# A change to a kernel

A Trainium2 kernel in raw Bass. Each change is traced through the code before it is run; then its result is given, and at the end why.

## The inputs

From the reference program:

~~~python
D_MODEL = 1024
BATCH = 1
SEQ = 512
DEPTH = 1
D_MIX = D_MODEL
M_HEADS = 4
M_HEAD_DIM = 128
D_MLSTM = M_HEADS * M_HEAD_DIM
D_GMLP = D_MIX - D_MLSTM
G_GROUPS = 4
G_DIM = D_GMLP // G_GROUPS
CHUNK = 128
CONV_K = 4
N_EXPERTS = 32
TOP_K = 4
D_FF = D_MODEL
SWIGLU_LIMIT = 7.0
SWIGLU_ALPHA = 1.702
MOE_BLOCK = 128
EPS = 1e-6
PROJ_SIZES = (D_MLSTM, D_MLSTM, D_MLSTM, D_MLSTM, M_HEADS, M_HEADS, D_GMLP, D_GMLP)
D_PROJ = sum(PROJ_SIZES)
kernel_name = "hybrid_mlstm_gmlp_moe"
_drawn_inputs = setup_inputs
def setup_inputs(seed: int = 0) -> dict:
    key = jax.random.key(seed)
    ks = jax.random.split(key, 24)
    nrm = lambda k, shape, s: jax.random.normal(k, shape, jnp.float32) * s
    L = DEPTH
    return {
        "x": nrm(ks[0], (BATCH, SEQ, D_MODEL), 1.0),
        "norm1_gain": 1.0 + nrm(ks[1], (L, D_MODEL), 0.05),
        "w_in": nrm(ks[2], (L, D_MODEL, D_PROJ), D_MODEL ** -0.5),
        "conv_qk": nrm(ks[3], (L, CONV_K, 2 * D_MLSTM), CONV_K ** -0.5),
        "b_igate": nrm(ks[4], (L, M_HEADS), 0.1),
        "b_fgate": jnp.linspace(3.0, 6.0, M_HEADS, dtype=jnp.float32)[None] + nrm(ks[5], (L, M_HEADS), 0.1),
        "mlstm_norm_gain": 1.0 + nrm(ks[6], (L, M_HEADS, M_HEAD_DIM), 0.05),
        "gmlp_ln_gain": 1.0 + nrm(ks[7], (L, D_GMLP), 0.05),
        "w_spatial": nrm(ks[8], (L, G_GROUPS, CHUNK, CHUNK), CHUNK ** -0.5),
        "b_spatial": 1.0 + nrm(ks[9], (L, G_GROUPS, CHUNK), 0.1),
        "gmlp_out_gain": 1.0 + nrm(ks[10], (L, D_GMLP), 0.05),
        "w_out": nrm(ks[11], (L, D_MIX, D_MODEL), D_MIX ** -0.5),
        "norm2_gain": 1.0 + nrm(ks[12], (L, D_MODEL), 0.05),
        "w_router": nrm(ks[13], (L, D_MODEL, N_EXPERTS), D_MODEL ** -0.5),
        "b_router": nrm(ks[14], (L, N_EXPERTS), 0.01),
        "w_up": nrm(ks[15], (L, N_EXPERTS, D_MODEL, 2 * D_FF), D_MODEL ** -0.5),
        "b_up": nrm(ks[16], (L, N_EXPERTS, 2 * D_FF), 0.02),
        "w_down": nrm(ks[17], (L, N_EXPERTS, D_FF, D_MODEL), D_FF ** -0.5),
        "b_down": nrm(ks[18], (L, N_EXPERTS, D_MODEL), 0.02),
        "final_gain": 1.0 + nrm(ks[19], (D_MODEL,), 0.05),
    }
def setup_inputs(seed=0):
    import zlib
    import numpy as np
    out = dict(_drawn_inputs(seed))
    spreads = {}
    factors = {'b_igate': 64.0, 'b_up': 6.246, 'b_down': 7.218}
    for name, (base, spread) in spreads.items():
        noise = np.random.default_rng([zlib.crc32(name.encode()), seed]).standard_normal(out[name].shape)
        drawn = base * np.exp(spread * noise) if base else spread * noise
        out[name] = __import__('jax').numpy.asarray(drawn.astype(out[name].dtype))
    for name, factor in factors.items():
        out[name] = (out[name] * factor).astype(out[name].dtype)
    return out
~~~

## The kernel

This version passes the check below. Parts that the changes do not touch are left out, as marked.

~~~python
import concourse.bass as bass
from concourse import mybir
from contextlib import ExitStack
f32 = mybir.dt.float32
i32 = mybir.dt.int32
u32 = mybir.dt.uint32
ALU = mybir.AluOpType
ACT = mybir.ActivationFunctionType
AXX = mybir.AxisListType.X
P = 128
T = 512
D = 1024
NT = T // P
NK = D // P
H = 4
HD = 128
DH = H * HD
NE = 32
# ... lines 19 to 27 left out
def hybrid_layer(nc, x, norm1_gain, w_in, conv_qk, b_igate, b_fgate, mlstm_norm_gain, gmlp_ln_gain,
# ... lines 29 to 31 left out
    with ctx:
# ... lines 33 to 47 left out
        ident = sb("ident", [P, P])
# ... lines 49 to 68 left out
        vaug = m(NT * H * 129).rearrange("p (c h d) -> p c h d", c=NT, h=H)
        wspT = m(DH)
        lng = m(DH)
# ... lines 72 to 74 left out
        gf = m(32).rearrange("p (c n) -> p c n", c=NT)
        gtmp = m(16).rearrange("p (c h) -> p c h", c=NT)
        lf = m(16)
        rtok = m(16)
        tq = m(64).rearrange("p (q c h) -> p q c h", q=4, c=NT)
# ... lines 80 to 86 stand in the diff
        logits = R[:, 7680:7808].rearrange("p (c n) -> p c n", c=NT)
        qkT = R[:, 8216:12312].rearrange("p (f t) -> p f t", f=8)
        osig = R[:, 12312:14360].rearrange("p (c n) -> p c n", c=NT)
        sigtmp = R[:, 12312:13336].rearrange("p (b n) -> p b n", b=2)
        ug = R[:, 14360:16408].rearrange("p (c n) -> p c n", c=NT)
        vg = R[:, 16408:18456].rearrange("p (c n) -> p c n", c=NT)
        G = R[:, 18456:24576]
# ... lines 94 to 99 left out
        AT = G[:, 0:1024].rearrange("p (b n) -> p b n", b=2)
        ND = G[:, 1024:1540].rearrange("p (h d) -> p h d", h=H)
        Cst = G[:, 1540:2056].rearrange("p (h d) -> p h d", h=H)
        hnT = G[:, 2572:4620].rearrange("p (b k t) -> p b k t", b=2, k=NK)
        negM = G[0:H, 4620:5132].rearrange("p (c t) -> p c t", c=NT)
        wr = G[:, 5136:5392].rearrange("p (k n) -> p k n", k=NK)
        rb = G[:, 5392:5424]
        wg = G[:, 5424:5488].rearrange("p (k n) -> p k n", k=NK)
        sel = G[0:H, 5608:6120].rearrange("p (h t) -> p h t", h=H)
        grp = [W[0][:, 4096 * i:4096 * (i + 1)].rearrange("p (k n) -> p k n", k=NK) for i in range(6)]
        QG, KG, VG, VGG, UG, OG = 4, 5, 0, 1, 2, 3
# ... lines 111 to 118 stand in the diff
        rows_src = ug[0:60, 1, 0:P]
        st_f = W[0][:, 9216:9220]
        off[0] = 8216
        def r(n):
            off[0] += n
            return R[:, off[0] - n:off[0]]
# ... lines 125 to 153 left out
        B = [ctx.enter_context(nc.psum_tensor(f"B{i}", [P, 512], f32)) for i in range(8)]
        s_tile = sems("s_tile", NT)
        s_rows, s_wg, s_small, s_late = sem("s_rows"), sem("s_wg"), sem("s_small"), sem("s_late")
        s_grp = sems("s_grp", 6)
        s_wo, s_xres = sem("s_wo"), sem("s_xres")
# ... lines 159 to 162 left out
        s_btok, s_rtok, s_rbT, s_q, s_tq, s_tqe = (sem("s_btok"), sem("s_rtok"), sem("s_rbT"), sem("s_q"),
                                                  sem("s_tq"), sem("s_tqe"))
        s_proj, s_pev = sem("s_proj"), sem("s_pev")
        s_conv, s_sig, s_qk = sem("s_conv"), sem("s_sig"), sem("s_qk")
        s_vnm, s_vsq, s_vh = sem("s_vnm"), sem("s_vsq"), sem("s_vh")
        s_wspT, s_wspe, s_wspm = sem("s_wspT"), sem("s_wspe"), sem("s_wspm")
        s_sp, s_hg, s_hsq, s_hgr = sem("s_sp"), sem("s_hg"), sem("s_hsq"), sem("s_hgr")
        s_nm, s_s, s_k = sem("s_nm"), sem("s_s"), sem("s_k")
        s_at, s_e, s_wt, s_kw = sem("s_at"), sem("s_e"), sem("s_wt"), sem("s_kw")
        s_p, s_nd = sem("s_p"), sem("s_nd")
        s_xc, s_lsq, s_hm = sem("s_xc"), sem("s_lsq"), sem("s_hm")
        s_hT, s_hTe, s_out, s_h, s_h2, s_hs = (sem("s_hT"), sem("s_hTe"), sem("s_out"), sem("s_h"), sem("s_h2"),
                                              sem("s_hs"))
        s_nT, s_nTe, s_lg, s_lge = sem("s_nT"), sem("s_nTe"), sem("s_lg"), sem("s_lge")
        s_rowst = sems("s_rowst", NT)
        s_trash = sem("s_trash")
        s_z = sem("s_z")
        s_rc, s_v8, s_ex = sem("s_rc"), sem("s_v8"), sem("s_ex")
        s_mk, s_cnt, s_nbb, s_bb, s_ug, s_tabs, s_tab = (sem("s_mk"), sem("s_cnt"), sem("s_nbb"), sem("s_bb"),
                                                                sem("s_ug"), sem("s_tabs"), sem("s_tab"))
        s_w = [[sems(f"s_w{par}_{third}_", 4) for third in range(3)] for par in range(2)]
        s_bias = sems("s_bias", 2)
        s_eused, s_bused = sem("s_eused"), sem("s_bused")
        m_xg, m_xp, m_xT = sem("m_xg"), sem("m_xp"), sem("m_xT")
# ... lines 187 to 193 left out
        s_xr, s_vr, s_hsr, s_lr, s_hr = sem("s_xr"), sem("s_vr"), sem("s_hsr"), sem("s_lr"), sem("s_hr")
# ... lines 195 to 204 left out
        def load_up(eng, par, h, e, part):
            g, ks = part // 2, slice(4 * (part % 2), 4 * (part % 2) + 4)
            src = w_up[0, e].rearrange("e (k p) (g h c) -> (e p) g h k c", p=P, g=2, h=2)
            eng.dma_start(up_half(par, h)[:, ks, g, :], src[:, g, h, ks]).then_inc(s_w[par][h][part], 16)
        def load_down(eng, par, e, part):
            ks = slice(2 * part, 2 * part + 2)
            src = w_down[0, e].rearrange("e (k p) n -> (e p) k n", p=P)
            eng.dma_start(down(par)[:, ks, :], src[:, ks]).then_inc(s_w[par][2][part], 16)
        NPART = 4
        AHEAD = 3
        def load_all(eng, par, h_or_down, e):
            for part in range(NPART):
                load_down(eng, par, e, part) if h_or_down == 2 else load_up(eng, par, h_or_down, e, part)
# ... lines 218 to 224 left out
                              dn[j:j + 1].broadcast_to([BT, QC])).then_inc(s_bias[par], 16)
        NBIAS = 2 * H * 16
        block = ctx.enter_context(nc.Block())
        @block.sync
# ... lines 229 to 243 stand in the diff
                sp.dma_start(hres[rows, :].rearrange("(p j) n -> p (j n)", j=H), xres[:, c, :]).then_inc(s_rowst[c], 16)
                sp.dma_start(hsrow[rows, :].rearrange("(p j) n -> p (j n)", j=H), HS[:, c % 2, :])\
# ... lines 246 to 265 stand in the diff
                    sp.wait_ge(s_eused, 2 * i + (par - 1))
                    e = bass.ts(2 * i + par, 1)
                    for n in range(3 * NPART):
                        third, part = divmod(n, NPART)
                        if n >= AHEAD:
                            t, q = divmod(n - AHEAD, NPART)
                            sp.wait_ge(s_w[par][t][q], 16 * i + 16)
                        load_down(sp, par, e, part) if third == 2 else load_up(sp, par, third, e, part)
                    load_bias(sp, par, e)
            sp.wait_ge(s_eused, NE - 1)
            sp.dma_start(W[0][:, 4096:5120], final_gain.rearrange("(a n) -> a n", a=1).broadcast_to([P, D]))\
                .then_inc(s_late, 16)
            sp.wait_ge(f_ready, 1)
# ... lines 279 to 282 left out
            for c in range(NT):
                sp.wait_ge(f_y, c + 1)
                sp.dma_start(out[0, P * c:P * (c + 1), :], W[0][:, D * c:D * (c + 1)]).then_inc(f_out, 16)
            sp.wait_ge(f_out, 16 * NT)
        @block.gpsimd
        def _(pool):
# ... lines 289 to 299 left out
            link(pool.memset(sel, 0.0))
            pool.affine_select(out=sel, in_=sel, compare_op=ALU.not_equal, fill=1.0, base=0,
                               pattern=[[-1, H], [0, P]], channel_multiplier=1).then_inc(s_const, 1)
            def rstd(col, n, done):
                link(pool.tensor_scalar(col, col, 1.0 / n, EPS, ALU.mult, ALU.add))
                pool.tensor_tensor(col, col, half[:, 0:col.shape[1]], ALU.pow).then_inc(done, 1)
            for c in range(NT):
                pool.wait_ge(s_xsq, c + 1)
                rstd(st[:, c:c + 1], D, s_xr)
            pool.wait_ge(s_wspe, 1)
# ... lines 310 to 327 stand in the diff
            pool.iota(iota_i, pattern=[[1, NBMAX]], base=0, channel_multiplier=0).then_inc(s_rc, 1)
            pool.iota(tokm_i, pattern=[[P, NT]], base=-T, channel_multiplier=1).then_inc(s_rc, 1)
            pool.iota(part_i[:, 0:1], pattern=[[0, 1]], base=0, channel_multiplier=1).then_inc(s_rc, 1)
            pool.memset(ones, 1.0).then_inc(s_rc, 1)
            pool.memset(zrow, 0.0).then_inc(s_rc, 1)
            link(pool.memset(stri, 1.0))
            pool.affine_select(out=stri, in_=stri, compare_op=ALU.is_gt, fill=0.0, base=0,
                               pattern=[[1, P]], channel_multiplier=-1).then_inc(s_rc, 1)
# ... lines 336 to 343 stand in the diff
            for c in range(NT):
                pool.wait_ge(s_rowst[c], 32)
            pool.wait_ge(s_trash, 32)
            pool.wait_ge(s_tab, 1)
            total = pool.value_load(base_tab[0:1, NE:NE + 1], min_val=NE, max_val=NBMAX - 1)
            def gather(g):
# ... lines 350 to 352 left out
                pool.indirect_dma_start(out=xg, out_offset=None, in_=hsrow,
                                        in_offset=bass.IndirectOffsetOnAxis(ap=idx_g[:, 0:1], axis=0))\
                    .then_inc(m_xg, 16)
            def scatter(g):
# ... lines 357 to 360 left out
                pool.indirect_dma_start(out=hres, out_offset=bass.IndirectOffsetOnAxis(ap=idx_s[:, 0:1], axis=0),
                                        in_=ysb, in_offset=None, compute_op=ALU.add).then_inc(m_sc, 16)
# ... lines 363 to 381 left out
            pool.wait_ge(m_xg, 16 * total + 16)
# ... lines 383 to 388 left out
        def _(act):
# ... lines 390 to 400 left out
            act.dma_start(lng, gmlp_ln_gain.broadcast_to([P, DH])).then_inc(s_small, 16)
            act.dma_start(rb, b_router.broadcast_to([P, NE])).then_inc(s_small, 16)
            act.dma_start(wr, w_router[0].rearrange("(k p) n -> p k n", p=P)).then_inc(s_late, 16)
            act.dma_start(wsp_src, w_spatial[0].rearrange("g t s -> t g s")).then_inc(s_late, 16)
            for c in range(NT):
                act.wait_ge(s_tile[c], 16)
                act.activation(qkT[:, 2 * c:2 * c + 2, :], xin[:, c, :].rearrange("p (a n) -> p a n", a=2), ACT.Square,
                               accum_out=st[:, c:c + 1]).then_inc(s_xsq, 1)
            act.wait_ge(s_gneg, 1)
            link(act.activation(gtmp, gtmp, ACT.Exp))
# ... lines 411 to 417 stand in the diff
                    if f >= 2:
                        act.wait_ge(s_qk, f - 1)
                    act.activation(sigtmp[:, f % 2, :], qkT[:, f, :], ACT.Sigmoid).then_inc(s_sig, 1)
            act.wait_ge(s_conv, 8)
            act.wait_ge(s_qk, 6)
# ... lines 423 to 481 stand in the diff
            total = act.value_load(base_tab[0:1, NE:NE + 1], min_val=NE, max_val=NBMAX - 1)
            with act.Fori(0, total) as g:
                for h in range(2):
                    act.wait_ge(m_gl[h], g + 1)
                    act.activation(sg[h], z[h][:, 0:128], ACT.Sigmoid, scale=ALPHA).then_inc(m_sg[h], 1)
                    act.wait_ge(m_A[h], g + 1)
                    act.activation(aT[h], B[3 + h][:, 0:P], ACT.Copy).then_inc(m_aT[h], 1)
            for c in range(NT):
                act.wait_ge(s_tile[c], 32)
                act.activation(W[0][:, 10240 + D * c:10240 + D * (c + 1)], W[0][:, D * c:D * (c + 1)], ACT.Square,
                               accum_out=st_f[:, c:c + 1]).then_inc(f_sq, 1)
        @block.vector
        def _(dve):
# ... lines 495 to 498 left out
            for c in range(NT):
                dve.wait_ge(s_xr, c + 1)
                V.tensor_scalar(xin[:, c, :], xin[:, c, :], st[:, c:c + 1], None, ALU.mult).then_inc(s_xs, 1)
# ... lines 502 to 522 left out
            def conv(f):
                dve.wait_ge(s_pev, f + 1)
# ... lines 525 to 534 left out
            def silu(f):
                dve.wait_ge(s_sig, f + 1)
                V.scalar_tensor_tensor(qkT[:, f, :], qkT[:, f, :], 1.0 if f < 4 else HD ** -0.5,
                                       sigtmp[:, f % 2, :], ALU.mult, ALU.mult).then_inc(s_qk, 1)
            def gates_rows():
# ... lines 540 to 561 left out
                V.tensor_tensor(Q[:, 3], negM, bT, ALU.subtract).then_inc(s_q, 1)
# ... lines 563 to 569 left out
                    gates_rows()
                conv(f)
                if f >= 1:
                    silu(f - 1)
# ... lines 574 to 592 stand in the diff
                dve.wait_ge(s_hsr, c + 1)
                V.tensor_scalar(hcat[:, c, DH:D], hcat[:, c, DH:D], st[:, 20 + c:21 + c], None, ALU.mult)\
                    .then_inc(s_hgr, 1)
            def exponents(c):
                dve.wait_ge(s_nm, c + 1)
# ... lines 598 to 616 stand in the diff
                    else:
                        if c < NT - 1:
                            V.scalar_tensor_tensor(Cst[:, h, :], Cst[:, h, :], tq[:, 2, c, h:h + 1], b[:, 258:387],
                                                   ALU.mult, ALU.add)
                        link(V.tensor_scalar(ND[:, h, :], b[:, 129:258], tq[:, 0, c, h:h + 1], None, ALU.mult))
                        V.tensor_tensor(ND[:, h, :], ND[:, h, :], b[:, 0:129], ALU.add).then_inc(s_nd, 1)
                dve.wait_ge(s_nd, H * (c + 1))
            def heads_norm(c):
                den, neg = st[:, 28:32], st[:, 32:36]
                hc = hcat[:, c, 0:DH].rearrange("p (h d) -> p h d", h=H)
                link(V.scalar_tensor_tensor(den, ND[:, :, HD], -1.0, ND[:, :, HD], ALU.mult, ALU.max))
                link(V.tensor_tensor(den, den, tq[:, 3, c, :], ALU.max))
                link(V.reciprocal(den, den))
                link(V.tensor_tensor(hc, ND[:, :, 0:HD], den.unsqueeze(2).broadcast_to([P, H, HD]), ALU.mult))
                link(V.tensor_reduce(neg, hc, AXX, ALU.add))
                link(V.tensor_scalar(neg, neg, -1.0 / HD, None, ALU.mult))
                V.tensor_tensor(hc, hc, neg.unsqueeze(2).broadcast_to([P, H, HD]), ALU.add).then_inc(s_xc, 1)
                dve.wait_ge(s_xc, c + 1)
            def heads_gate(c):
                dve.wait_ge(s_lr, c + 1)
                for h in range(H):
                    s = slice(HD * h, HD * (h + 1))
                    ins = V.scalar_tensor_tensor(hcat[:, c, s], hcat[:, c, s], st[:, 24 + h:25 + h], osig[:, c, s],
                                                 ALU.mult, ALU.mult)
                ins.then_inc(s_hm, 1)
# ... lines 642 to 648 stand in the diff
                for n in range(2):
                    dve.wait_ge(s_out, 2 * c + n + 1)
# ... lines 651 to 657 stand in the diff
                    dve.wait_ge(s_rowst[c - 2], 32)
                    dve.wait_ge(s_nT, 2 * (c - 1))
                V.tensor_scalar(HS[:, c % 2, :], xres[:, c, :], st[:, 40 + c:41 + c], None, ALU.mult).then_inc(s_hs, 1)
# ... lines 661 to 690 stand in the diff
                link(V.max(v8[:, c, :], logits[:, c, :]))
                link(V.max_index(i8[:, c, :], v8[:, c, :], logits[:, c, :]))
            V.tensor_tensor(gate, v8[:, :, 0:TOPK], v8[:, :, 0:1].broadcast_to([P, NT, TOPK]), ALU.subtract)\
                .then_inc(s_v8, 1)
# ... lines 695 to 703 left out
            V.tensor_reduce(Mk, OH.rearrange("p c k e -> p c e k"), AXX, ALU.add).then_inc(s_mk, 1)
# ... lines 705 to 714 left out
            V.tensor_scalar(nbb[0:NE, :], ones[0:NE, :], cnt[0:NE, 4:5], None, ALU.mult).then_inc(s_nbb, 1)
# ... lines 716 to 737 left out
            V.tensor_tensor(Gv[:, :, 1, :].rearrange("p (c k) g -> p c k g", c=NT),
                            Gv[:, :, 1, :].rearrange("p (c k) g -> p c k g", c=NT),
                            gate.unsqueeze(3).broadcast_to([P, NT, TOPK, NBMAX]), ALU.mult).then_inc(s_ug, 1)
# ... lines 741 to 746 left out
            def block_steps(g, par):
                bu = bias_up[par].rearrange("p (g h c) -> p g h c", g=2, h=2)
                for h in range(2):
                    dve.wait_ge(m_u[h], g + 1)
                    V.tensor_tensor(z[h].rearrange("p (g c) -> p g c", g=2), B[h][:, 0:256].rearrange("p (g c) -> p g c", g=2),
                                    bu[:, :, h, :], ALU.add).then_inc(m_z[h], 1)
# ... lines 753 to 760 left out
                    V.tensor_tensor(z[h][:, 128:256], z[h][:, 128:256], sg[h], ALU.mult).then_inc(m_act[h], 1)
# ... lines 762 to 764 left out
                V.tensor_tensor(ysb, B[5][:, 0:QC], bias_dn[par], ALU.add).then_inc(m_yb, 1)
                dve.wait_ge(m_yb, g + 1)
                V.tensor_scalar(ysb, ysb, gate_tab[:, bass.ts(g, 1)], None, ALU.mult).then_inc(m_ys, 1)
# ... lines 768 to 782 left out
            dve.wait_ge(s_late, 48)
            for c in range(NT):
                dve.wait_ge(f_r, c + 1)
                tile = W[0][:, D * c:D * (c + 1)]
                V.scalar_tensor_tensor(tile, tile, st_f[:, c:c + 1], W[0][:, 4096:5120], ALU.mult, ALU.mult)\
                    .then_inc(f_y, 1)
        @block.tensor
        def _(pe):
# ... lines 791 to 800 stand in the diff
            pe.wait_ge(s_const, 1)
            pe.wait_ge(s_rows, 96)
            nc.tensor.transpose(B[5][:, 0:60], rows_src, ident[0:60, 0:60]).then_inc(s_rT, 1)
            for c in range(NT):
                pe.wait_ge(s_xs, c + 1)
                for hf in range(2):
                    if c >= 1:
                        pe.wait_ge(s_xTe, 2 * c + hf - 1)
                    for k in range(4):
                        ins = nc.tensor.transpose(B[6 + hf][:, P * k:P * (k + 1)],
# ... lines 811 to 819 left out
            for f in range(8):
                slot, col = (QG, KG)[f // 4], 128 * (f % 4)
                project(f, lambda k: grp[slot][:, k, col:col + 128], lambda k: xnT[:, k, :], slot)
                if f == 1:
                    pe.wait_ge(s_lf, 1)
                    pe.wait_ge(s_const, 4)
                    mm(B[5][:, 0:16], tri, lf, start=True, stop=True).then_inc(s_btok, 1)
# ... lines 827 to 832 left out
            for c in range(NT):
                tokens(8 + c, c, VG)
            pe.wait_ge(s_q, 1)
            for q in range(4):
                for c in range(NT):
                    o = 16 * q + 4 * c
                    ins = mm(B[5][:, o:o + 4], Q[:, q, c, :], ident[0:H, 0:H], start=True, stop=True)
            ins.then_inc(s_tq, 1)
            pe.wait_ge(s_late, 32)
# ... lines 842 to 860 stand in the diff
                t = slice(P * c, P * (c + 1))
# ... lines 862 to 879 stand in the diff
                if c < NT - 1:
                    pe.wait_ge(s_kw, H * (c + 1))
                for h in range(H):
# ... lines 883 to 934 stand in the diff
                mm(B[0][0:NE, 0:1], Mk[:, c, :], ones[:, 0:1], start=(c == 0), stop=(c == NT - 1))
            for c in range(NT):
                for d in range(c + 1):
                    ins = mm(B[2][:, NE * c:NE * (c + 1)], stri if d == c else ones, Mk[:, d, :],
# ... lines 939 to 941 left out
            mm(B[1][:, 0:NE + 1], nbb[0:NE, :], tre[0:NE, 0:NE + 1], start=True, stop=True).then_inc(s_bb, 1)
# ... lines 943 to 947 left out
            def transpose_block(g):
                pe.wait_ge(m_xg, 16 * g + 16)
# ... lines 950 to 952 left out
            def transpose_act(g, h):
                pe.wait_ge(m_act[h], g + 1)
                nc.tensor.transpose(B[3 + h][:, 0:P], z[h][:, 128:256], ident[:]).then_inc(m_A[h], 1)
            pe.wait_ge(s_tab, 1)
            transpose_block(0)
            with pe.Fori(0, NE // 2) as i:
                for par in range(2):
                    first = pe.value_load(base_tab[0:1, bass.ts(2 * i + par, 1)], min_val=0, max_val=NBMAX - 2)
                    last = pe.value_load(base_tab[0:1, bass.ts(2 * i + par + 1, 1)], min_val=1, max_val=NBMAX - 1)
                    for part in range(NPART):
                        pe.wait_ge(s_w[par][0][part], 16 * i + 16)
                        pe.wait_ge(s_w[par][1][part], 16 * i + 16)
                    pe.nop(nofuse=True)
                    with pe.Fori(first, last) as g:
# ... lines 967 to 979 left out
                        for part in range(NPART):
                            pe.wait_ge(s_w[par][2][part], 16 * i + 16)
# ... lines 982 to 992 left out
                    mm(B[6][0:BT, 0:2], ident[:, 0:BT], ident[:, 0:2], start=True, stop=True).then_inc(s_eused, 1)
# ... lines 994 to 1014 left out
~~~

## The check

Each version is built for the chip and then run in the instruction-level simulator with its race detector on. The run must end, and the outputs must be finite and agree with the reference within bounds. A version can fail by a data race, a semaphore race, a deadlock, NaN or inf, wrong values, a read of memory that it has not written, or a refusal by the build. The simulator fills memory that was never written with NaN and refuses most reads of bytes that still belong to an earlier tile.

## Change 1, to the kernel above

~~~diff
--- before.py
+++ after.py
@@ -80,7 +80,8 @@
         st = m(64)
         R = W[1]
         xnT = R[:, 0:4096].rearrange("p (k t) -> p k t", k=NK)
-        hcat = R[:, 0:4096].rearrange("p (c n) -> p c n", c=NT)
+        HT = R[:, 0:2048].rearrange("p (b k t) -> p b k t", b=2, k=NK)
+        HS = R[:, 2048:4096].rearrange("p (b n) -> p b n", b=2)
         qkpre = R[:, 4096:8216].rearrange("p (f t) -> p f t", f=8)
         WT = R[:, 4096:6144].rearrange("p (c n) -> p c n", c=NT)
         kw = R[:, 6144:7680].rearrange("p (c n) -> p c n", c=3)
@@ -111,8 +112,7 @@
         wo = W[0][:, 2 * UPH:3 * UPH].rearrange("p (k n) -> p k n", k=NK)
         S = W[0][:, UPH:2 * UPH]
         xres = S[:, 0:4096].rearrange("p (c n) -> p c n", c=NT)
-        HT = S[:, 4096:6144].rearrange("p (b k t) -> p b k t", b=2, k=NK)
-        HS = S[:, 6144:8192].rearrange("p (b n) -> p b n", b=2)
+        hcat = S[:, 4096:8192].rearrange("p (c n) -> p c n", c=NT)
         vsqj = G[:, 2056:2568]
         sq1k = R[:, 16408:17432]
         wsp_src = ug[:, 0, :].rearrange("p (g s) -> p g s", g=H)
@@ -229,15 +229,14 @@
         def _(sp):
             for c in range(NT):
                 sp.dma_start(xin[:, c, :], x[0, P * c:P * (c + 1), :]).then_inc(s_tile[c], 16)
-            for slot, c0 in ((QG, 0), (KG, 512), (VG, 1024), (VGG, 2568), (UG, 2056), (OG, 1536)):
+            for slot, c0 in ((QG, 0), (KG, 512), (VG, 1024), (OG, 1536), (VGG, 2568), (UG, 2056)):
                 sp.dma_start(grp[slot], wcols(c0)).then_inc(s_grp[slot], 16)
             sp.wait_ge(s_proj, 8)
             sp.dma_start(wo, w_out[0].rearrange("(k p) n -> p k n", p=P)).then_inc(s_wo, 16)
-            sp.wait_ge(s_proj, 16)
+            sp.wait_ge(s_proj, 24)
+            for c in range(NT):
+                sp.dma_start(xres[:, c, :], x[0, P * c:P * (c + 1), :]).then_inc(s_xres, 16)
             load_all(sp, 0, 0, slice(0, 1))
-            sp.wait_ge(s_proj, 24)
-            for c in range(NT):
-                sp.dma_start(xres[:, c, :], x[0, P * c:P * (c + 1), :]).then_inc(s_xres, 16)
             for c in range(NT):
                 sp.wait_ge(s_hs, c + 1)
                 rows = slice(P * H * c, P * H * (c + 1))
@@ -246,20 +245,19 @@
                     .then_inc(s_rowst[c], 16)
             sp.wait_ge(s_out, 2 * NT)
             load_all(sp, 0, 2, slice(0, 1))
-            for c in range(NT):
-                sp.wait_ge(s_rowst[c], 32)
             sp.wait_ge(s_lge, NT)
-            load_all(sp, 0, 1, slice(0, 1))
             load_bias(sp, 0, slice(0, 1))
             load_bias(sp, 1, slice(1, 2))
+            for c in range(NT):
+                sp.wait_ge(s_rowst[c], 32)
+            load_all(sp, 0, 1, slice(0, 1))
+            load_all(sp, 1, 2, slice(1, 2))
+            sp.wait_ge(s_v8, 1)
+            load_all(sp, 1, 0, slice(1, 2))
             sp.wait_ge(s_tab, 1)
             sp.wait_ge(s_trash, 32)
-            for n in range(3 * NPART):
-                third, part = divmod(n, NPART)
-                if n >= AHEAD:
-                    t, q = divmod(n - AHEAD, NPART)
-                    sp.wait_ge(s_w[1][t][q], 16)
-                load_down(sp, 1, slice(1, 2), part) if third == 2 else load_up(sp, 1, third, slice(1, 2), part)
+            sp.wait_ge(m_xg, 16)
+            load_all(sp, 1, 1, slice(1, 2))
             with sp.Fori(1, NE // 2) as i:
                 for par in range(2):
                     sp.wait_ge(s_bused, 2 * i + (par - 1))
@@ -310,18 +308,18 @@
             pool.affine_select(out=wspT.rearrange("p (g t) -> p g t", g=H), in_=wspT.rearrange("p (g t) -> p g t", g=H),
                                compare_op=ALU.is_ge, fill=0.0, base=0,
                                pattern=[[0, H], [1, P]], channel_multiplier=-1).then_inc(s_wspm, 1)
-            for c in range(NT):
+            def heads(c):
+                pool.wait_ge(s_lsq, H * (c + 1))
+                rstd(st[:, 24:28], HD, s_lr)
+            def gate_in(c):
                 pool.wait_ge(s_vsq, c + 1)
                 rstd(st[:, 16 + c:17 + c], DH, s_vr)
-            for c in range(NT):
+            def gate_out(c):
                 pool.wait_ge(s_hsq, c + 1)
                 rstd(st[:, 20 + c:21 + c], DH, s_hsr)
-            for c in range(NT):
-                pool.wait_ge(s_lsq, H * (c + 1))
-                rstd(st[:, 24:28], HD, s_lr)
-                if c >= 1:
-                    pool.wait_ge(s_h2, c)
-                    rstd(st[:, 39 + c:40 + c], D, s_hr)
+            for step, c in ((heads, 0), (gate_in, 0), (heads, 1), (heads, 2), (gate_in, 1), (heads, 3), (gate_in, 2),
+                            (gate_out, 0), (gate_out, 1), (gate_in, 3), (gate_out, 2), (gate_out, 3)):
+                step(c)
             pool.wait_ge(s_p, NT * H)
             pool.wait_ge(s_hm, NT)
             pool.wait_ge(s_hgr, NT)
@@ -336,8 +334,9 @@
             link(pool.memset(tre, 1.0))
             pool.affine_select(out=tre, in_=tre, compare_op=ALU.is_gt, fill=0.0, base=0,
                                pattern=[[1, 36]], channel_multiplier=-1).then_inc(s_rc, 1)
-            pool.wait_ge(s_h2, NT)
-            rstd(st[:, 43:44], D, s_hr)
+            for c in range(NT):
+                pool.wait_ge(s_h2, c + 1)
+                rstd(st[:, 40 + c:41 + c], D, s_hr)
             pool.wait_ge(s_rc, 7)
             for buf in (hres, hsrow):
                 pool.dma_start(buf[T * H:NROW, :], zrow).then_inc(s_trash, 16)
@@ -411,7 +410,7 @@
             act.activation(gtmp, gtmp, ACT.Ln, bias=1.0).then_inc(s_gln, 1)
             for n in range(8):
                 act.wait_ge(s_proj, n + 1)
-                act.activation(qkpre[:, n, 3:515], B[n % 4][:], ACT.Copy).then_inc(s_pev, 1)
+                act.activation(qkpre[:, n, 3:515], B[n % 2][:], ACT.Copy).then_inc(s_pev, 1)
                 if n >= 1:
                     f = n - 1
                     act.wait_ge(s_conv, f + 1)
@@ -423,59 +422,65 @@
             act.activation(sigtmp[:, 1, :], qkT[:, 7, :], ACT.Sigmoid).then_inc(s_sig, 1)
             for c in range(NT):
                 act.wait_ge(s_proj, 9 + c)
-                act.activation(vaug[:, c, :, 0:HD], B[c][:].rearrange("p (h d) -> p h d", h=H), ACT.Copy)\
+                act.activation(vaug[:, c, :, 0:HD], B[c % 2][:].rearrange("p (h d) -> p h d", h=H), ACT.Copy)\
                     .then_inc(s_pev, 1)
             act.wait_ge(s_tq, 1)
             act.activation(tq, B[5][:, 0:64].rearrange("p (q c h) -> p q c h", q=4, c=NT), ACT.Exp).then_inc(s_tqe, 1)
-            for c in range(NT):
+            act.wait_ge(s_qk, 8)
+            def sigmoid_o(c):
                 act.wait_ge(s_proj, 13 + c)
-                act.activation(vg[:, c, :], B[c][:], ACT.Gelu_apprx_tanh, accum_out=st[:, 8 + c:9 + c])\
+                act.activation(osig[:, c, :], B[c % 2][:], ACT.Sigmoid).then_inc(s_pev, 1)
+            def gelu_vg(c):
+                act.wait_ge(s_proj, 17 + 2 * c)
+                act.activation(vg[:, c, :], B[0][:], ACT.Gelu_apprx_tanh, accum_out=st[:, 8 + c:9 + c])\
                     .then_inc(s_pev, 1)
-            for c in range(NT):
-                act.wait_ge(s_proj, 17 + c)
-                act.activation(ug[:, c, :], B[c][:], ACT.Gelu_apprx_tanh).then_inc(s_pev, 1)
+            def gelu_u(c):
+                act.wait_ge(s_proj, 18 + 2 * c)
+                act.activation(ug[:, c, :], B[1][:], ACT.Gelu_apprx_tanh).then_inc(s_pev, 1)
+            def after_squares():
+                if squares[0]:
+                    act.wait_ge(*squares[0])
+            squares = [None]
+            def squares_vg(c):
                 act.wait_ge(s_vnm, c + 1)
-                if c >= 1:
-                    act.wait_ge(s_vsq, c)
+                after_squares()
                 act.activation(vsqj, vg[:, c, :], ACT.Square, bias=st[:, 12 + c:13 + c],
                                accum_out=st[:, 16 + c:17 + c]).then_inc(s_vsq, 1)
-            act.wait_ge(s_qk, 8)
-            for c in range(NT):
-                act.wait_ge(s_proj, 21 + c)
-                act.activation(osig[:, c, :], B[c][:], ACT.Sigmoid).then_inc(s_pev, 1)
+                squares[0] = (s_vsq, c + 1)
             def squares_gating(c):
                 act.wait_ge(s_hg, c + 1)
-                act.wait_ge(*((s_hsq, c) if c >= 1 else (s_vsq, NT)))
+                after_squares()
                 act.activation(vsqj, hcat[:, c, DH:D], ACT.Square, accum_out=st[:, 20 + c:21 + c]).then_inc(s_hsq, 1)
+                squares[0] = (s_hsq, c + 1)
             def exps(c):
                 act.wait_ge(s_at, c + 1)
                 act.activation(AT[:, c % 2, :], AT[:, c % 2, :], ACT.Exp).then_inc(s_e, 1)
                 if c < NT - 1:
                     act.wait_ge(s_k, c + 1)
                     for h in range(H):
-                        act.activation(kw[:, c, HD * h:HD * (h + 1)], B[2][:, HD * h:HD * (h + 1)], ACT.Copy,
+                        act.activation(kw[:, c, HD * h:HD * (h + 1)], B[4][:, HD * h:HD * (h + 1)], ACT.Copy,
                                        scale=tq[:, 1, c, h:h + 1]).then_inc(s_kw, 1)
             def squares_heads(c):
                 act.wait_ge(s_xc, c + 1)
-                act.wait_ge(*((s_lsq, H * c) if c >= 1 else (s_hsq, NT)))
+                after_squares()
                 for h in range(H):
                     act.activation(vsqj[:, HD * h:HD * (h + 1)], hcat[:, c, HD * h:HD * (h + 1)], ACT.Square,
                                    accum_out=st[:, 24 + h:25 + h]).then_inc(s_lsq, 1)
+                squares[0] = (s_lsq, H * (c + 1))
             def squares_h(c):
                 act.wait_ge(s_h, 2 * (c + 1))
                 if c >= 1:
                     act.wait_ge(s_h2, c)
                 act.activation(sq1k, xres[:, c, :], ACT.Square, accum_out=st[:, 40 + c:41 + c]).then_inc(s_h2, 1)
             for c in range(NT):
-                squares_gating(c)
-            exps(0)
-            for c in range(NT):
-                if c + 1 < NT:
-                    exps(c + 1)
-                squares_heads(c)
-                if c >= 1:
-                    squares_h(c - 1)
-            squares_h(NT - 1)
+                sigmoid_o(c)
+                exps(c)
+            for step, c in ((gelu_vg, 0), (squares_heads, 0), (squares_vg, 0), (gelu_u, 0), (squares_heads, 1),
+                            (gelu_vg, 1), (squares_heads, 2), (squares_vg, 1), (gelu_u, 1), (squares_heads, 3),
+                            (gelu_vg, 2), (squares_vg, 2), (squares_gating, 0), (gelu_u, 2), (squares_gating, 1),
+                            (gelu_vg, 3), (squares_vg, 3), (squares_gating, 2), (gelu_u, 3), (squares_gating, 3),
+                            (squares_h, 0), (squares_h, 1), (squares_h, 2), (squares_h, 3)):
+                step(c)
             act.wait_ge(s_v8, 1)
             act.activation(gate, gate, ACT.Exp).then_inc(s_ex, 1)
             act.wait_ge(s_tab, 1)
@@ -574,19 +579,19 @@
             silu(7)
             dve.wait_ge(s_wspT, 1)
             V.tensor_copy(wspT, B[4][:]).then_inc(s_wspe, 1)
-            for c in range(NT):
-                dve.wait_ge(s_pev, 13 + c)
+            def vg_mean(c):
+                dve.wait_ge(s_pev, 17 + 2 * c)
                 V.tensor_scalar(st[:, 12 + c:13 + c], st[:, 8 + c:9 + c], -1.0 / DH, None, ALU.mult).then_inc(s_vnm, 1)
-            for c in range(NT):
+            def vg_norm(c):
                 dve.wait_ge(s_vr, c + 1)
                 link(V.tensor_scalar(vg[:, c, :], vg[:, c, :], st[:, 12 + c:13 + c], st[:, 16 + c:17 + c],
                                      ALU.add, ALU.mult))
                 V.tensor_tensor(vg[:, c, :], vg[:, c, :], lng, ALU.mult).then_inc(s_vh, 1)
-            for c in range(NT):
+            def gating(c):
                 dve.wait_ge(s_sp, c + 1)
-                dve.wait_ge(s_pev, 20)
+                dve.wait_ge(s_pev, 18 + 2 * c)
                 for g in range(H):
-                    ins = V.scalar_tensor_tensor(hcat[:, c, DH + P * g:DH + P * (g + 1)], B[6 + c % 2][:, P * g:P * (g + 1)],
+                    ins = V.scalar_tensor_tensor(hcat[:, c, DH + P * g:DH + P * (g + 1)], B[7][:, P * g:P * (g + 1)],
                                                  rowsT[:, 56 + g:57 + g], ug[:, c, P * g:P * (g + 1)], ALU.add, ALU.mult)
                 ins.then_inc(s_hg, 1)
             def gating_norm(c):
@@ -598,19 +603,19 @@
                 if c >= 2:
                     dve.wait_ge(s_wt, c - 1)
                 for h in range(H):
-                    ins = V.scalar_tensor_tensor(AT[:, c % 2, P * h:P * (h + 1)], B[0][:, P * h:P * (h + 1)],
+                    ins = V.scalar_tensor_tensor(AT[:, c % 2, P * h:P * (h + 1)], B[2][:, P * h:P * (h + 1)],
                                                  rtok[:, H * c + h:H * c + h + 1], maskneg, ALU.add, ALU.add)
                 ins.then_inc(s_at, 1)
             def weights(c):
                 dve.wait_ge(s_e, c + 1)
                 dve.wait_ge(s_s, c + 1)
-                V.tensor_tensor(WT[:, c, :], AT[:, c % 2, :], B[1][:], ALU.mult).then_inc(s_wt, 1)
+                V.tensor_tensor(WT[:, c, :], AT[:, c % 2, :], B[3][:], ALU.mult).then_inc(s_wt, 1)
             def numerators(c):
                 if c >= 1:
                     dve.wait_ge(s_hm, c)
                 for h in range(H):
                     dve.wait_ge(s_p, H * c + h + 1)
-                    b = B[3 + h % 2]
+                    b = B[5 + h % 2]
                     if c == 0:
                         V.tensor_copy(Cst[:, h, :], b[:, 258:387])
                         V.tensor_copy(ND[:, h, :], b[:, 0:129]).then_inc(s_nd, 1)
@@ -642,7 +647,7 @@
             def cat_evac(c):
                 for hf in range(2):
                     dve.wait_ge(s_hT, 2 * c + hf + 1)
-                    V.tensor_tensor(HT[:, c % 2, 4 * hf:4 * hf + 4, :], B[7][:].rearrange("p (k t) -> p k t", k=4),
+                    V.tensor_tensor(HT[:, c % 2, 4 * hf:4 * hf + 4, :], B[2 + hf][:].rearrange("p (k t) -> p k t", k=4),
                                     rowsT[:, 8 + 4 * hf:12 + 4 * hf].unsqueeze(2).broadcast_to([P, 4, P]), ALU.mult)\
                         .then_inc(s_hTe, 1)
             def residual(c):
@@ -651,7 +656,7 @@
                     if c == 0 and n == 0:
                         dve.wait_ge(s_xres, 16 * NT)
                     s = slice(512 * n, 512 * (n + 1))
-                    V.tensor_tensor(xres[:, c, s], B[5 + n][:], xres[:, c, s], ALU.add).then_inc(s_h, 1)
+                    V.tensor_tensor(xres[:, c, s], B[n][:], xres[:, c, s], ALU.add).then_inc(s_h, 1)
             def second_norm(c):
                 dve.wait_ge(s_hr, c + 1)
                 if c >= 2:
@@ -661,30 +666,32 @@
             def norm_evac(c):
                 for hf in range(2):
                     dve.wait_ge(s_nT, 2 * c + hf + 1)
-                    V.tensor_tensor(hnT[:, c % 2, 4 * hf:4 * hf + 4, :], B[7][:].rearrange("p (k t) -> p k t", k=4),
+                    V.tensor_tensor(hnT[:, c % 2, 4 * hf:4 * hf + 4, :], B[4 + hf][:].rearrange("p (k t) -> p k t", k=4),
                                     n2g[:, 4 * hf:4 * hf + 4].unsqueeze(2).broadcast_to([P, 4, P]), ALU.mult)\
                         .then_inc(s_nTe, 1)
                 dve.wait_ge(s_lg, c + 1)
-                V.tensor_tensor(logits[:, c, :], B[7][:, 0:NE], rb, ALU.add).then_inc(s_lge, 1)
-            for c in range(NT):
-                gating_norm(c)
+                V.tensor_tensor(logits[:, c, :], B[6][:, 0:NE], rb, ALU.add).then_inc(s_lge, 1)
+            def heads(c):
+                numerators(c)
+                heads_norm(c)
+            for c in range(NT):
+                exponents(c)
+                weights(c)
             dve.wait_ge(s_tqe, 1)
-            exponents(0)
-            weights(0)
-            for c in range(NT + 2):
-                if c + 1 < NT:
-                    exponents(c + 1)
-                    weights(c + 1)
-                if c < NT:
-                    numerators(c)
-                    heads_norm(c)
-                    heads_gate(c)
-                if 1 <= c <= NT:
-                    cat_evac(c - 1)
-                    residual(c - 1)
-                    second_norm(c - 1)
-                if c >= 2:
-                    norm_evac(c - 2)
+            for step, c in ((heads, 0), (vg_mean, 0), (heads_gate, 0), (heads, 1), (heads_gate, 1), (vg_norm, 0),
+                            (heads, 2), (vg_mean, 1), (heads_gate, 2), (heads, 3), (vg_norm, 1), (heads_gate, 3),
+                            (vg_mean, 2), (gating, 0), (vg_norm, 2), (gating, 1), (gating_norm, 0), (vg_mean, 3),
+                            (gating, 2), (vg_norm, 3), (gating_norm, 1), (gating, 3), (gating_norm, 2),
+                            (gating_norm, 3), (cat_evac, 0), (cat_evac, 1)):
+                step(c)
+            for c in range(NT):
+                residual(c)
+                if c + 2 < NT:
+                    cat_evac(c + 2)
+                if c >= 1:
+                    norm_evac(c - 1)
+                second_norm(c)
+            norm_evac(NT - 1)
             dve.wait_ge(s_rc, 7)
             dve.wait_ge(s_lge, NT)
             for c in range(NT):
@@ -791,10 +798,10 @@
             mm = nc.tensor.matmul
             def project(n, lhs, rhs, slot):
                 pe.wait_ge(s_grp[slot], 16)
-                if n >= 4:
-                    pe.wait_ge(s_pev, n - 3)
+                if n >= 2:
+                    pe.wait_ge(s_pev, n - 1)
                 for k in range(NK):
-                    ins = mm(B[n % 4][:], lhs(k), rhs(k), start=(k == 0), stop=(k == NK - 1))
+                    ins = mm(B[n % 2][:], lhs(k), rhs(k), start=(k == 0), stop=(k == NK - 1))
                 ins.then_inc(s_proj, 1)
             def tokens(n, c, slot):
                 project(n, lambda k: xnT[:, k, P * c:P * (c + 1)], lambda k: grp[slot][:, k, :], slot)
@@ -842,19 +849,11 @@
             for g in range(H):
                 ins = nc.tensor.transpose(B[4][:, P * g:P * (g + 1)], wsp_src[:, g, :], ident[:])
             ins.then_inc(s_wspT, 1)
-            for c in range(NT):
-                tokens(12 + c, c, VGG)
-            for c in range(NT):
-                tokens(16 + c, c, UG)
-            for c in range(NT):
-                tokens(20 + c, c, OG)
-            pe.wait_ge(s_wspm, 1)
-            for c in range(NT):
+            def spatial(c):
                 pe.wait_ge(s_vh, c + 1)
-                if c >= 2:
-                    pe.wait_ge(s_hg, c - 1)
+                pe.wait_ge(*((s_hg, c) if c >= 1 else (s_wspm, 1)))
                 for g in range(H):
-                    ins = mm(B[6 + c % 2][:, P * g:P * (g + 1)], wspT[:, P * g:P * (g + 1)], vg[:, c, P * g:P * (g + 1)],
+                    ins = mm(B[7][:, P * g:P * (g + 1)], wspT[:, P * g:P * (g + 1)], vg[:, c, P * g:P * (g + 1)],
                              start=True, stop=True)
                 ins.then_inc(s_sp, 1)
             def chunk_products(c):
@@ -862,18 +861,18 @@
                 if c >= 1:
                     pe.wait_ge(s_at, c)
                 for h in range(H):
-                    ins = mm(B[0][:, P * h:P * (h + 1)], sel[:, h, :], negM[:, c, :], start=True, stop=True)
+                    ins = mm(B[2][:, P * h:P * (h + 1)], sel[:, h, :], negM[:, c, :], start=True, stop=True)
                 ins.then_inc(s_nm, 1)
                 if c >= 1:
                     pe.wait_ge(s_wt, c)
                 for h in range(H):
-                    ins = mm(B[1][:, P * h:P * (h + 1)], qkT[:, H + h, t], qkT[:, h, t], start=True, stop=True)
+                    ins = mm(B[3][:, P * h:P * (h + 1)], qkT[:, H + h, t], qkT[:, h, t], start=True, stop=True)
                 ins.then_inc(s_s, 1)
                 if c < NT - 1:
                     if c >= 1:
                         pe.wait_ge(s_kw, H * c)
                     for h in range(H):
-                        ins = nc.tensor.transpose(B[2][:, P * h:P * (h + 1)], qkT[:, H + h, t], ident[:])
+                        ins = nc.tensor.transpose(B[4][:, P * h:P * (h + 1)], qkT[:, H + h, t], ident[:])
                     ins.then_inc(s_k, 1)
             def chunk_heads(c):
                 pe.wait_ge(s_wt, c + 1)
@@ -883,52 +882,71 @@
                     i = H * c + h
                     if i >= 2:
                         pe.wait_ge(s_nd, i - 1)
-                    b = B[3 + h % 2]
+                    b = B[5 + h % 2]
                     ins = mm(b[:, 0:129], WT[:, c, P * h:P * (h + 1)], vaug[:, c, h, :], start=True, stop=True)
                     if c >= 1:
                         ins = mm(b[:, 129:258], qkT[:, h, P * c:P * (c + 1)], Cst[:, h, :], start=True, stop=True)
                     if c < NT - 1:
                         ins = mm(b[:, 258:387], kw[:, c, HD * h:HD * (h + 1)], vaug[:, c, h, :], start=True, stop=True)
                     ins.then_inc(s_p, 1)
-            def transposes(src, done, c, hf, before):
-                if before:
-                    pe.wait_ge(*before)
-                for k in range(4):
-                    ins = nc.tensor.transpose(B[7][:, P * k:P * (k + 1)], src[:, P * (4 * hf + k):P * (4 * hf + k + 1)], ident[:])
-                ins.then_inc(done, 1)
+            def transposes(src, bank, done):
+                for hf in range(2):
+                    for k in range(4):
+                        ins = nc.tensor.transpose(B[bank + hf][:, P * k:P * (k + 1)],
+                                                  src[:, P * (4 * hf + k):P * (4 * hf + k + 1)], ident[:])
+                    ins.then_inc(done, 1)
+            def cat(c):
+                pe.wait_ge(s_hm, c + 1)
+                pe.wait_ge(s_hgr, c + 1)
+                if c >= 1:
+                    pe.wait_ge(s_hTe, 2 * c)
+                transposes(hcat[:, c, :], 2, s_hT)
+            def project_out(c):
+                pe.wait_ge(s_hTe, 2 * c + 2)
+                for n in range(2):
+                    if c >= 1:
+                        pe.wait_ge(s_h, 2 * (c - 1) + n + 1)
+                    for k in range(NK):
+                        ins = mm(B[n][:], HT[:, c % 2, k, :], wo[:, k, 512 * n:512 * (n + 1)],
+                                 start=(k == 0), stop=(k == NK - 1))
+                    ins.then_inc(s_out, 1)
+            def router(c):
+                pe.wait_ge(s_hs, c + 1)
+                if c >= 1:
+                    pe.wait_ge(s_nTe, 2 * c)
+                transposes(HS[:, c % 2, :], 4, s_nT)
+                pe.wait_ge(s_nTe, 2 * c + 2)
+                if c >= 1:
+                    pe.wait_ge(s_lge, c)
+                for k in range(NK):
+                    ins = mm(B[6][:, 0:NE], hnT[:, c % 2, k, :], wr[:, k, :], start=(k == 0), stop=(k == NK - 1))
+                ins.then_inc(s_lg, 1)
+            pe.wait_ge(s_qk, 8)
+            for c in range(NT):
+                tokens(12 + c, c, OG)
+                chunk_products(c)
+            for c in range(NT):
+                tokens(16 + 2 * c, c, VGG)
+                if c < 2:
+                    chunk_heads(2 * c)
+                else:
+                    spatial(2 * (c - 2))
+                tokens(17 + 2 * c, c, UG)
+                if c < 2:
+                    chunk_heads(2 * c + 1)
+                else:
+                    spatial(2 * (c - 2) + 1)
             pe.wait_ge(s_pev, 24)
-            pe.wait_ge(s_qk, 8)
-            chunk_products(0)
-            for it in range(NT + 2):
-                if it + 1 < NT:
-                    chunk_products(it + 1)
-                if it < NT:
-                    chunk_heads(it)
-                if 1 <= it <= NT:
-                    c = it - 1
-                    pe.wait_ge(s_hm, c + 1)
-                    pe.wait_ge(s_hgr, c + 1)
-                    transposes(hcat[:, c, :], s_hT, c, 0, (s_lge, c - 1) if c >= 2 else None)
-                    transposes(hcat[:, c, :], s_hT, c, 1, (s_hTe, 2 * c + 1))
-                    pe.wait_ge(s_hTe, 2 * c + 2)
-                    pe.wait_ge(s_wo, 16)
-                    for n in range(2):
-                        if c >= 1:
-                            pe.wait_ge(s_h, 2 * (c - 1) + n + 1)
-                        for k in range(NK):
-                            ins = mm(B[5 + n][:], HT[:, c % 2, k, :], wo[:, k, 512 * n:512 * (n + 1)],
-                                     start=(k == 0), stop=(k == NK - 1))
-                        ins.then_inc(s_out, 1)
-                if it >= 2:
-                    c = it - 2
-                    pe.wait_ge(s_hs, c + 1)
-                    transposes(HS[:, c % 2, :], s_nT, c, 0, (s_lge, c) if c == NT - 1 else None)
-                    transposes(HS[:, c % 2, :], s_nT, c, 1, (s_nTe, 2 * c + 1))
-                    pe.wait_ge(s_nTe, 2 * c + 2)
-                    pe.wait_ge(s_late, 32)
-                    for k in range(NK):
-                        ins = mm(B[7][:, 0:NE], hnT[:, c % 2, k, :], wr[:, k, :], start=(k == 0), stop=(k == NK - 1))
-                    ins.then_inc(s_lg, 1)
+            pe.wait_ge(s_wo, 16)
+            cat(0)
+            cat(1)
+            for c in range(NT):
+                project_out(c)
+                if c + 2 < NT:
+                    cat(c + 2)
+                if c >= 1:
+                    router(c - 1)
+            router(NT - 1)
             pe.wait_ge(s_mk, 1)
             pe.wait_ge(s_rc, 7)
             for c in range(NT):
~~~

### Trace

1. Hunks in order.
 - Aliases: `hcat` moves to `S[:, 4096:8192]`; `HT` and `HS` move to `R[:, 0:2048]` and `R[:, 2048:4096]`.
 - Sync queue: weight group order; `xres` loads and the expert 0 first half now wait for `s_proj` 24; the bias loads and expert 1 loads are reordered around `s_lge`, `s_rowst`, `s_v8`, `s_tab`, `s_trash` and `m_xg`.
 - Pool: `rstd` calls become a step list; `s_hr` work moves after the constants.
 - Scalar: projection banks go from `B[n % 4]` to `B[n % 2]`; the sigmoid of o comes first, interleaved with `exps`; keys are read from B[4]; `after_squares` guards `vsqj`.
 - Vector: exponents use B[2], weights B[3], numerators B[5]/B[6], gating B[7], cat B[2]/B[3], residual B[0]/B[1], norm B[4]/B[5], logits B[6]; `s_tqe` is waited for after all exponents.
 - Tensor: same banks; `project` waits `s_pev` n-1; the waits on `s_wspm` and `s_pev` 24 move; new helpers `cat`, `project_out`, `router`.

2. SBUF homes. `wo` holds 8 x 1024 columns, so UPH is 8192 and `S` is `W[0][:, 8192:16384]`. Then `xres` lies on grp 2 (UG) and `hcat` on grp 3 (OG). Does a write to `hcat` meet a projection still reading OG? The first write is in `heads_norm(0)`, after `s_p` 1. That comes from `chunk_heads(0)`, issued after `tokens(12..15, OG)`, and matmuls complete in program order. `xres` loads after `s_proj` 24, the end of UG's readers.

3. `HT` and `HS` lie on `xnT`. `cat_evac(0)` writes `HT` after `s_hT` 1, whose transposes follow all 24 projections on the tensor queue. `HS` is written later still. Both are free by then.

4. Projection slots. `project(n)` uses B[n % 2] and waits for `s_pev` n-1 when n >= 2. For n = 2 it waits for 1, the evacuation of n = 0 from B[0]. For n = 12 it waits for 11, the evacuation of n = 10. For n = 23 it waits for 22. `gelu_vg(c)` reads B[0] for n = 16+2c and `gelu_u(c)` reads B[1] for n = 17+2c. The evacuation order on ScalarE is 16, 17, 18 and so on, which matches the counts.

5. B[5] passes from the `tq` values to the chunk heads. `act.activation(tq, B[5][:, 0:64]...)` reads it. `chunk_heads(0)` writes it after `s_wt` 1, which needs `s_e` 1, an increment by a later instruction on ScalarE, whose queue is strict FIFO. That path closes the question for B[5].

6. B[4] passes from the spatial weights to the keys. The tensor queue issues `nc.tensor.transpose(B[4][:, P * g:P * (g + 1)], wsp_src...)` and increments `s_wspT`. VectorE then does `dve.wait_ge(s_wspT, 1)` and `V.tensor_copy(wspT, B[4][:]).then_inc(s_wspe, 1)`. The next writer of B[4] is now `chunk_products(0)`: `nc.tensor.transpose(B[4][:, P * h:P * (h + 1)], qkT[:, H + h, t], ident[:])`. Which wait holds that write until the copy has read the bank?
 - After the `s_wspT` increment the tensor queue meets `pe.wait_ge(s_qk, 8)`. `s_qk` 8 is incremented in `silu(7)`, which VectorE issues before the copy, so it says nothing about the copy.
 - `tokens(12, 0, OG)` waits for `s_grp[OG]` 16 (a DMA) and `s_pev` 11 (ScalarE). Neither follows from the copy.
 - In `chunk_products(0)` the waits on `s_at`, `s_wt` and `s_kw` are all under `if c >= 1`, so they are skipped.
 - `s_wspe` is waited for by the pool only, and `s_wspm` is waited for by the tensor queue only in `spatial(0)`, much later, after the third VGG projection.
 No path runs from the copy to the transposes.

7. Before the change the key transposes went to B[2], and `pe.wait_ge(s_wspm, 1)` stood ahead of every chunk product. `s_wspm` follows `s_wspe` through the pool, so the copy was always finished. The new bank and the moved wait together remove that order. At c = 1 the wait `s_at` 1 comes from `exponents(0)`, which is behind the copy on VectorE; only c = 0 is open. In time, the copy usually finishes during the eight 512-column matmuls of `tokens(12)`, but nothing orders it. The Trainium skill's PSUM page states that TensorE writing a bank and quadrant while VectorE reads it is a collision, which the hardware does not arbitrate, and that such accesses need a semaphore guard. Here both accesses cover the same bytes.

8. `tq` itself. `exps(0)` runs `act.activation(kw..., scale=tq[:, 1, 0, h:h + 1])`, reading what ScalarE wrote just before. Earlier, VectorE waited for `s_tqe` before `exponents(0)`, so `s_at` 1 carried that completion back to ScalarE. Now `dve.wait_ge(s_tqe, 1)` stands after all four exponents and weights. For c = 0, ScalarE waits for `s_qk` 8, `s_proj` 13, `s_at` 1 and `s_k` 1. The latest ScalarE completion those carry is `s_pev` 11, which precedes the `tq` exponential. Two instructions, the sigmoid and the exponential of AT, stand between writer and reader. The Trainium skill's VectorE page reports that a ScalarE accumulator output used as the next op's `scale` can be read stale without a semaphore. So this is a second unordered pair.

9. Scratch `vsqj`: each user waits for the previous one, for example `squares_heads(1)` for `s_vsq` 1. The `st[:, 24:28]` columns: `squares_heads(1)` overwrites them after `s_xc` 2, which VectorE reaches after `heads_gate(0)`, their reader. The order holds.

10. Does the new interleaving close a cycle? The pool order is heads 0, gate_in 0, heads 1, heads 2, gate_in 1, heads 3, gate_in 2, gate_out 0, and ScalarE produces squares as heads 0, vg 0, heads 1, heads 2, vg 1, heads 3, vg 2, gating 0. They agree. `spatial(0)` needs `s_vh` 1 from `vg_norm(0)`, which waits for `s_vr` 1 and stands behind `heads_gate(1)` on VectorE. The tensor queue has issued chunk heads 2 and 3 by then. No cycle appears.

11. Tail banks. `cat(0)` writes B[2] and B[3], read last by exponents and weights (3), which precede `s_hm` 1. `project_out(0)` follows `s_pev` 24. `router(0)` writes B[4] and B[5]: the last reads of both come before `s_hs` 1. Logits use B[6] with `s_lge`. The moved expert 1 loads into `R` follow `s_lge`, `s_v8` or `m_xg`; the exact places of the routing tables are in left-out lines, and nothing is concluded from them.

12. Weighing. The B[4] write against the wspT copy in step 6 has no ordering path and comes first in program order; the `tq` read follows it. Values would probably be right in the simulated timing, so the race detector is the likely reporter. The forecast is a data race on PSUM bank 4.

Verdict before the run: it fails with a data race (chance of passing: 5 in 100).

### Result

The version failed with a data race.

~~~text
PsumBankConflict: PSUM bank conflict (core 0): PE WRITE(B4) and the earlier DVE READ(B4) both use PSUM bank 4, partitions 0-31, and nothing orders them: the earlier instruction is DVE instruction #88 and engine PE is only synchronized with DVE instructions through #87.
Prior Instruction I-1028 : DVE TensorCopy wait:S[s_wspT]>=1 out=[dt.float32@misc_set+2064:[[3640, 128], [1, 512]]] in=[dt.float32@B4_set:[[512, 128], [1, 512]]]  update:S[s_wspe]++1
Current Instruction I-1848 :  PE Matmult out=[dt.float32@B4_set:[[512, 128], [1, 128]]] in=[dt.float32@ident_set:[[128, 128], [1, 128]], dt.float32@W1_set+10264:[[24576, 128], [1, 128]]] start_tensor_calc=True stop_tensor_calc=True is_transpose=True tile_size=(128, 128) tile_position=(0, 0) 
~~~

## Trying a fix

Step 6 found it: PE's B4 write (I-1848) is the first key transpose, and DVE #88 (I-1028) the unguarded `wspT` copy; `s_qk` 8 reaches only #87. Restoring `s_wspm` before the products supplies order and covers `sel`. Step 8's `tq` read needs `s_tqe` 1 on ScalarE.

~~~diff
--- before.py
+++ after.py
@@ -428,4 +428,5 @@
             act.activation(tq, B[5][:, 0:64].rearrange("p (q c h) -> p q c h", q=4, c=NT), ACT.Exp).then_inc(s_tqe, 1)
             act.wait_ge(s_qk, 8)
+            act.wait_ge(s_tqe, 1)
             def sigmoid_o(c):
                 act.wait_ge(s_proj, 13 + c)
@@ -923,4 +924,5 @@
                 ins.then_inc(s_lg, 1)
             pe.wait_ge(s_qk, 8)
+            pe.wait_ge(s_wspm, 1)
             for c in range(NT):
                 tokens(12 + c, c, OG)
~~~

`s_wspm` 1 follows the pool's wait for `s_wspe` 1, so the copy has read B4 before any key transpose. `s_tqe` 1 completes `tq` before it serves as scale. Neither producer depends on work behind the new waits, so no cycle is expected. The printed step lists and bank handovers agree. The main risk is the earlier expert 1 and bias loads, which may overlap routing tables placed in left-out lines. Chance of passing: 77 in 100.

The patched version passed the check.

The run confirms that the patched version passes, though not on a chip. It does not test either hunk alone. The B4 race is cured, with more order than needed: `tokens(12, 0, OG)` and the first products now also wait for the copy and the pool's mask. A wait for `s_wspe` 1 just before the chunk 0 key transposes would suffice for this pair.

## Why change 1 failed

Before the change, the key transposes used B[2], and `pe.wait_ge(s_wspm, 1)` stood ahead of all chunk products.

Rule, from the PSUM page of the Trainium skill and enforced by the message: TensorE writes and VectorE reads of one bank and quadrant need a semaphore guard. A chip does not arbitrate; an overlap raises `PSUM_COLLISION` and can corrupt the read. Whether the overlap would occur in real timing is not run.

The trace in hindsight. Step 6 decided it, and step 7 named the lost protection. One slip, in step 1: "`xres` loads and the expert 0 first half now wait for `s_proj` 24". The `xres` loads already waited for 24; only the expert load moved, from 16. The finding does not rest on it.

The second unordered pair, of step 8, is absent from the patched version, which adds `act.wait_ge(s_tqe, 1)` ahead of `exps(0)`. No run shows whether that pair alone would be reported. The closures in steps 2 to 4 and 9 to 10 fit the later pass, since the patch leaves the lines they rest on alone. Step 5 fits it too, but the added `s_tqe` wait now also lies on its path, so the pass does not test queue order alone. Step 11 left the routing tables open because of left-out lines; the pass shows no fault there in the simulator. Step 7's timing estimate is a guess.

To carry over. When a change renumbers PSUM banks or moves a wait, list for each bank concerned the last accesses by other engines before the first new one, and find a path of semaphore waits from each of them to it. The path may start at the access or at a later compute instruction of its queue, as in step 5; check trip 0 apart where waits stand under `if c >= 1`.
